# Reordered expert-gate summing and scatter schedule, rotated value-phase PSUM banks, later gate reloads, and an early Sqrt table load

A Trainium2 kernel in raw Bass, reviewed for correctness before it was run.

## The reference

~~~python
import math
import jax, jax.numpy as jnp
from jax import lax
import numpy as np
D_MODEL = 2048
BATCH = 1
SEQ = 512
DEPTH = 1
P_DIM = 256
CONV_CH = 1024
CONV_WIDTH = 31
ATTN_HEADS = 8
ATTN_HEAD_DIM = 64
ATTN_V_DIM = 2 * ATTN_HEAD_DIM
Q_BLOCK = 128
N_BRANCHES = 2
PEER_HEADS = 8
PEER_N_KEYS = 128
PEER_N_EXPERTS = PEER_N_KEYS * PEER_N_KEYS
PEER_KEY_DIM = 256
PEER_HALF = PEER_KEY_DIM // 2
PEER_TOPK = 16
TOKEN_BLOCK = 128
LN_EPS = 1e-5
ALPHA = (2.0 * DEPTH) ** 0.25
BETA = (8.0 * DEPTH) ** -0.25
COL_CONV = 2 * CONV_CH
COL_Q = ATTN_HEADS * 2 * ATTN_HEAD_DIM
COL_K = ATTN_HEADS * 2 * ATTN_HEAD_DIM
COL_V = ATTN_HEADS * ATTN_V_DIM
COL_GATE = N_BRANCHES * D_MODEL
IN_COLS = COL_CONV + COL_Q + COL_K + COL_V + COL_GATE
SPLITS = (COL_CONV, COL_CONV + COL_Q, COL_CONV + COL_Q + COL_K, COL_CONV + COL_Q + COL_K + COL_V)
kernel_name = "hybrid_conv_diffattn_peer_deepnorm"
def lambda_init(layer_idx):
    return 0.8 - 0.6 * math.exp(-0.3 * layer_idx)
def layer_norm(x, g, b):
    xf = x.astype(jnp.float32)
    mu = jnp.mean(xf, axis=-1, keepdims=True)
    var = jnp.mean(jnp.square(xf - mu), axis=-1, keepdims=True)
    return ((xf - mu) * lax.rsqrt(var + LN_EPS)).astype(x.dtype) * g + b
def rms_norm(x, g):
    xf = x.astype(jnp.float32)
    ms = jnp.mean(jnp.square(xf), axis=-1, keepdims=True)
    return (xf * lax.rsqrt(ms + LN_EPS)).astype(x.dtype) * g
def alibi_slopes():
    return jnp.asarray(2.0 ** (-8.0 * np.arange(1, ATTN_HEADS + 1) / ATTN_HEADS), dtype=jnp.float32)
def conformer_conv(a, dw_w, dw_b, ln_g, ln_b, w_pw):
    h = a[..., :CONV_CH] * jax.nn.sigmoid(a[..., CONV_CH:])
    h = lax.conv_general_dilated(
        h, dw_w.astype(h.dtype), window_strides=(1,), padding=[(CONV_WIDTH - 1, 0)],
        dimension_numbers=('NWC', 'WIO', 'NWC'), feature_group_count=CONV_CH) + dw_b
    h = layer_norm(h, ln_g, ln_b)
    h = jax.nn.silu(h)
    return h @ w_pw
def diff_attention(q, k, v, lam, lam_init, subln_g, w_o, slopes):
    B, S, _ = q.shape
    nb = S // Q_BLOCK
    scale = ATTN_HEAD_DIM ** -0.5
    qb = q.reshape(B, nb, Q_BLOCK, ATTN_HEADS, 2, ATTN_HEAD_DIM).transpose(1, 0, 3, 4, 2, 5)
    kh = k.reshape(B, S, ATTN_HEADS, 2, ATTN_HEAD_DIM).transpose(0, 2, 3, 1, 4)
    vh = v.reshape(B, S, ATTN_HEADS, ATTN_V_DIM).transpose(0, 2, 1, 3)
    kpos = jnp.arange(S)
    def block(args):
        qblk, bi = args
        s = jnp.einsum('bhmqd,bhmkd->bhmqk', qblk, kh).astype(jnp.float32) * scale
        qpos = bi * Q_BLOCK + jnp.arange(Q_BLOCK)
        dist = qpos[:, None] - kpos[None, :]
        bias = -slopes[:, None, None] * dist.astype(jnp.float32)[None]
        s = jnp.where((dist >= 0)[None, None, None], s + bias[None, :, None], -jnp.inf)
        pr = jax.nn.softmax(s, axis=-1)
        a = pr[:, :, 0] - lam * pr[:, :, 1]
        return jnp.einsum('bhqk,bhkv->bhqv', a.astype(vh.dtype), vh)
    o = lax.map(block, (qb, jnp.arange(nb)))
    o = o.transpose(1, 0, 3, 2, 4).reshape(B, S, ATTN_HEADS, ATTN_V_DIM)
    o = rms_norm(o, subln_g) * (1.0 - lam_init)
    return o.reshape(B, S, ATTN_HEADS * ATTN_V_DIM) @ w_o
def peer(x, w_q, sub_keys, u_tab, v_tab):
    B, S, D = x.shape
    xt = x.reshape((B * S) // TOKEN_BLOCK, TOKEN_BLOCK, D)
    def block(xb):
        q = (xb @ w_q).reshape(TOKEN_BLOCK, PEER_HEADS, 2, PEER_HALF)
        s = jnp.einsum('thcd,hcnd->thcn', q, sub_keys).astype(jnp.float32)
        vals, idx = lax.top_k(s, PEER_TOPK)
        cand = vals[:, :, 0, :, None] + vals[:, :, 1, None, :]
        cand_ids = idx[:, :, 0, :, None] * PEER_N_KEYS + idx[:, :, 1, None, :]
        best, pos = lax.top_k(cand.reshape(TOKEN_BLOCK, PEER_HEADS, PEER_TOPK * PEER_TOPK), PEER_TOPK)
        ids = jnp.take_along_axis(cand_ids.reshape(TOKEN_BLOCK, PEER_HEADS, PEER_TOPK * PEER_TOPK), pos, axis=-1)
        g = jax.nn.softmax(best, axis=-1)
        u = u_tab[ids]
        v = v_tab[ids]
        h = jax.nn.gelu(jnp.einsum('td,thkd->thk', xb, u))
        w = (g * h.astype(jnp.float32)).astype(xb.dtype)
        return jnp.einsum('thk,thkd->td', w, v)
    return lax.map(block, xt).reshape(B, S, D)
def setup_inputs(seed: int = 0) -> dict:
    key = jax.random.key(seed)
    ks = jax.random.split(key, 32)
    f32 = jnp.float32
    L, D = DEPTH, D_MODEL
    def nrm(k, shape, scale):
        return jax.random.normal(k, shape, f32) * scale
    w_in = jnp.concatenate([
        nrm(ks[2], (L, D, COL_CONV), D ** -0.5),
        nrm(ks[3], (L, D, COL_Q + COL_K), D ** -0.5),
        nrm(ks[4], (L, D, COL_V), BETA * D ** -0.5),
        nrm(ks[5], (L, D, COL_GATE), D ** -0.5),
    ], axis=-1)
    return {
        "x": nrm(ks[0], (BATCH, SEQ, D), 1.0),
        "p": nrm(ks[1], (DEPTH, BATCH, SEQ, P_DIM), 1.0),
        "w_in": w_in,
        "b_gate": nrm(ks[6], (L, COL_GATE), 0.02),
        "conv_dw_w": nrm(ks[7], (L, CONV_WIDTH, 1, CONV_CH), CONV_WIDTH ** -0.5),
        "conv_dw_b": nrm(ks[8], (L, CONV_CH), 0.02),
        "conv_ln_g": 1.0 + nrm(ks[9], (L, CONV_CH), 0.02),
        "conv_ln_b": nrm(ks[10], (L, CONV_CH), 0.02),
        "conv_w_out": nrm(ks[11], (L, CONV_CH, D), BETA * CONV_CH ** -0.5),
        "attn_lambda_q1": nrm(ks[12], (L, ATTN_HEAD_DIM), 0.1),
        "attn_lambda_k1": nrm(ks[13], (L, ATTN_HEAD_DIM), 0.1),
        "attn_lambda_q2": nrm(ks[14], (L, ATTN_HEAD_DIM), 0.1),
        "attn_lambda_k2": nrm(ks[15], (L, ATTN_HEAD_DIM), 0.1),
        "attn_subln_g": 1.0 + nrm(ks[16], (L, ATTN_V_DIM), 0.02),
        "attn_w_o": nrm(ks[17], (L, COL_V, D), BETA * COL_V ** -0.5),
        "w_out": nrm(ks[18], (L, D, D), BETA * D ** -0.5),
        "ln1_g": 1.0 + nrm(ks[19], (L, D), 0.02),
        "ln1_b": nrm(ks[20], (L, D), 0.02),
        "peer_w_q": nrm(ks[21], (L, D, PEER_HEADS * PEER_KEY_DIM), D ** -0.5),
        "peer_sub_keys": nrm(ks[22], (L, PEER_HEADS, 2, PEER_N_KEYS, PEER_HALF), PEER_HALF ** -0.5),
        "peer_u": nrm(ks[23], (L, PEER_N_EXPERTS, D), D ** -0.5),
        "peer_v": nrm(ks[24], (L, PEER_N_EXPERTS, D), BETA),
        "ln2_g": 1.0 + nrm(ks[25], (L, D), 0.02),
        "ln2_b": nrm(ks[26], (L, D), 0.02),
        "ple_w_proj": nrm(ks[27], (L, P_DIM, D), BETA * P_DIM ** -0.5),
        "ple_w_gate": nrm(ks[28], (L, D, D), D ** -0.5),
        "ple_b_gate": nrm(ks[29], (L, D), 0.02),
    }
def reference(x, p, w_in, b_gate, conv_dw_w, conv_dw_b, conv_ln_g, conv_ln_b, conv_w_out,
              attn_lambda_q1, attn_lambda_k1, attn_lambda_q2, attn_lambda_k2, attn_subln_g, attn_w_o,
              w_out, ln1_g, ln1_b, peer_w_q, peer_sub_keys, peer_u, peer_v, ln2_g, ln2_b,
              ple_w_proj, ple_w_gate, ple_b_gate):
    B, S, D = x.shape
    slopes = alibi_slopes()
    for i in range(DEPTH):
        lam_init = lambda_init(i)
        proj = x @ w_in[i]
        a_conv, q, k, v, g_logits = jnp.split(proj, SPLITS, axis=-1)
        y_conv = conformer_conv(a_conv, conv_dw_w[i], conv_dw_b[i], conv_ln_g[i], conv_ln_b[i], conv_w_out[i])
        lam = (jnp.exp(jnp.sum(attn_lambda_q1[i] * attn_lambda_k1[i]).astype(jnp.float32))
               - jnp.exp(jnp.sum(attn_lambda_q2[i] * attn_lambda_k2[i]).astype(jnp.float32)) + lam_init)
        y_attn = diff_attention(q, k, v, lam, lam_init, attn_subln_g[i], attn_w_o[i], slopes)
        gates = jax.nn.sigmoid(g_logits + b_gate[i]).reshape(B, S, N_BRANCHES, D)
        mixed = gates[:, :, 0] * y_conv + gates[:, :, 1] * y_attn
        x = layer_norm(ALPHA * x + mixed @ w_out[i], ln1_g[i], ln1_b[i])
        x = layer_norm(ALPHA * x + peer(x, peer_w_q[i], peer_sub_keys[i], peer_u[i], peer_v[i]), ln2_g[i], ln2_b[i])
        e = p[i] @ ple_w_proj[i]
        x = x + jax.nn.sigmoid(x @ ple_w_gate[i] + ple_b_gate[i]) * e
    return x
_drawn_inputs = setup_inputs
def setup_inputs(seed=0):
    import zlib
    import numpy as np
    out = dict(_drawn_inputs(seed))
    spreads = {}
    factors = {'b_gate': 5.839,
     'conv_dw_b': 3.31,
     'conv_ln_g': 4.55,
     'conv_ln_b': 5.011,
     'attn_lambda_q2': 6.65,
     'attn_subln_g': 3.994,
     'ln2_g': 2.843,
     'ln2_b': 3.023,
     'ple_b_gate': 8.0}
    for name, (base, spread) in spreads.items():
        noise = np.random.default_rng([zlib.crc32(name.encode()), seed]).standard_normal(out[name].shape)
        drawn = base * np.exp(spread * noise) if base else spread * noise
        out[name] = __import__('jax').numpy.asarray(drawn.astype(out[name].dtype))
    for name, factor in factors.items():
        out[name] = (out[name] * factor).astype(out[name].dtype)
    return out
~~~

## The kernel before

This version passed the check below.

Parts that the change does not touch are left out, as marked.

~~~python
from contextlib import ExitStack
import concourse.bass as bass
from concourse import mybir
P = 128
F32 = mybir.dt.float32
F32R = mybir.dt.float32r
U32 = mybir.dt.uint32
ALU = mybir.AluOpType
ACT = mybir.ActivationFunctionType
AX = mybir.AxisListType
D = 2048
T = 512
TT = T // P
KD = D // P
CH = 1024
NH = 8
W = 31
NK = 128
TOPK = 16
PH = 8
ALPHA = 2.0 ** 0.25
LAM0 = 0.2
EPS = 1e-5
# ... lines 24 to 27 left out
U4 = 2 * PH
U5 = 128
U6 = 128
U7 = 2
# ... lines 32 to 37 left out
B5 = B4 + 2 * U4
B6 = B5 + 2 * U5
B7 = B6 + 2 * U6
B8 = B7 + 2 * U7
NB = B8 + 2 * U8
NU = NB // 2
AHEAD = 4
FIRST_GATE_TAIL = 3 * NH
TD = T - P
NX = 32
TU = TD - NX
NJ = P // NX
NP = PH * TOPK
NRT = 6
PRE = 10
POST = PRE + 8 * NRT
RING = 4
NXP = NP // NJ
NUP = NXP + NP
NTG = 24
TILE_DOTS = [j % 4 != 3 for j in range(32)]
POST_DOTS = [j % 5 != 4 and j < 20 for j in range(4 * (64 - POST))]
assert sum(TILE_DOTS) == NTG and NTG * NRT + sum(POST_DOTS) == NUP and NTG % RING == 0
assert NTG < NXP <= 2 * NTG
PUTS = 3 * NP
PUT_ROW = [6 + 154 * j // PUTS for j in range(PUTS)]
SUM_BLOCKS = 204
LEAD = 2
DVE_LO = B5 + 4 * PRE
C_BIAS, C_LNG, C_LNB, C_SLOPE, NCPAR = W, W + 1, W + 2, W + 3, W + 5
V_LN1G, V_LN1B, V_LN2G, V_LN2B, V_PLEB, V_BG, V_SUB = 0, 16, 32, 48, 64, 80, 112
NPV = 113
def build(nc, ws, xT, pT, cpar, pvec, lamT, keysT, u_tab, v_tab, out):
    out2 = out.rearrange("b t d -> (b t) d")
    gate_sp = nc.dram_tensor("gate_spill", (2 * KD, P, T), F32).ap()
    eg_sp = nc.dram_tensor("expert_spill", (NK, P, 2, TD), F32).ap()
    eg_flat = eg_sp.rearrange("k p c (t o) -> (k p c t) o", o=1)
    with ExitStack() as ctx:
        def sem(name):
            return ctx.enter_context(nc.semaphore(name))
        KB = 1024
        base = 16512
        size = 212832 - 64
        ctx.enter_context(nc.sbuf_tensor("arena", [P, size // 4], F32))
        def at(name, offset, shape, dt=F32):
            n = 4
            for s in shape[1:]:
                n *= s
            assert offset + n <= size, (name, offset + n, size)
            return nc.alloc_sbuf_tensor_at(name, shape, dt, offset=base + offset)
        o_raw, o_whi, o_wlo, o_ahi, o_alo, o_r, o_s, o_c = [
            k * KB for k in (0, 16, 32, 48, 80, 112, 144, 176)]
        raw = at("raw", o_raw, [P, 2, 2, 1024])
        whi = at("whi", o_whi, [P, 4, 1024], F32R)
        wlo = at("wlo", o_wlo, [P, 4, 1024], F32R)
        ahi = at("ahi", o_ahi, [P, KD, T], F32R)
        alo = at("alo", o_alo, [P, KD, T], F32R)
# ... lines 95 to 127 left out
        sub8 = small("sub8", [P, 1])
        eps = small("eps", [P, 1])
        gcol = small("gcol", [P, TD // P])
        o_phase = c[0]
# ... lines 132 to 142 left out
        rrms = small("rrms", [P, TT])
        assert c[0] <= o_phase + 12 * KB
        acc = sc[:, 0]
        o_after_ln = o_phase + 12 * KB
# ... lines 147 to 151 left out
        zero = small("zero", [P, TD])
        assert c[0] <= size
        c[0] = o_s
        qT = small("qT", [P, T])
# ... lines 156 to 159 left out
        aT = small("aT", [P, 2, T])
        assert c[0] <= o_s + 16 * KB
        c[0] = o_phase
        sq = small("sq", [P, 2, T])
        std = small("std", [P, T])
        rstd = small("rstd", [P, T])
        nrm = small("nrm", [P, 2, T])
        assert c[0] <= o_after_ln
        c[0] = o_after_ln
        gl = small("gl", [P, 2, 2, T])
        mt = small("mt", [P, T])
        xr = small("xr", [P, 2, T])
        msum = small("msum", [P, T])
        assert c[0] <= size
        keys = at("keys", o_after_ln, [P, 2 * PH, NK])
        c[0] = o_phase
        s4 = small("s4", [P, TT, NK])
        s4b = small("s4b", [P, TT, NK])
        cand = small("cand", [P, TT, TOPK * TOPK])
        assert c[0] <= o_after_ln
        c[0] = o_after_ln + 8 * KB
        qs = small("qs", [P, 2, T])
        assert c[0] <= size
        c[0] = o_s
        top = small("top", [P, 2, TT, TOPK])
# ... lines 185 to 234 left out
        ps = [ctx.enter_context(nc.psum_tensor(f"bank{i}", [P, T], F32)) for i in range(4)]
        quad = ctx.enter_context(nc.psum_tensor("quad", [P, D], F32))
# ... lines 237 to 282 left out
        offs_ok = sem("offs_ok")
        sum_ok = sem("sum_ok")
        put = [sem(f"put{a}") for a in range(TD // P)]
        evac5 = sem("evac5")
        gelu_out = [sem("gelu_out0"), sem("gelu_out1")]
        hg_in = [sem(f"hg_in{i}") for i in range(2)]
# ... lines 289 to 303 left out
        yacc_used = sem("yacc_used")
        w_ok = sem("w_ok")
        evac6 = sem("evac6")
        p_in = sem("p_in")
# ... lines 308 to 316 left out
        def _(sp):
# ... lines 318 to 369 left out
                load_unit(B3 // 2 + U3 - 2 + s, s)
            def expert_loads(first, n):
                with sp.Fori(0, n) as i:
                    for s in range(2):
                        load_unit(2 * i + first + (B4 // 2 + s), s)
            def load_hg(k, s):
                k2 = sp.snap(k * 2)
                sp.dma_start(hg[:, s], eg_sp[bass.ds(k2, 2)].rearrange("k p c t -> p k c t")
                             ).then_inc(hg_in[s], 16)
            expert_loads(0, U4 // 2 + POST)
            for k in range(2 * (64 - POST)):
                load_unit(B5 // 2 + 2 * POST + k, k % 2)
                if k == 2:
                    sp.dma_start(pin[:], pT).then_inc(p_in, 16)
                if k == 6:
                    for a in range(TD // P):
                        sp.wait_ge(put[a], 16 * NP)
                    for s in range(2):
                        sp.wait_ge(gelu_out[s], 16 * 4)
                    for s in range(2):
                        load_hg(s, s)
                if k in (9, 10):
                    sp.wait_ge(w_ok, 2 * (k - 7) - 2)
                    load_hg(k - 7, k - 9)
            def group_loads(g, first=False, hg_pairs=4):
                for k in range(8):
                    if first and k in (0, 2):
                        for s in range(2):
                            sp.wait_ge(gelu_out[s], 16 * (6 if k == 0 else U5 // 2))
                    if first and k == 0:
                        for pair in range(2):
                            sp.wait_ge(w_ok, 6 + 2 * pair)
                            load_hg(4 + pair, pair)
                    load_unit(g * 8 + (B6 // 2 + k), k % 2)
                    if k % 2 == 1 and k // 2 < hg_pairs:
                        sp.wait_ge(w_ok, g * 8 + (8 + k + 1))
                        load_hg(sp.snap(g * 4 + (6 + k // 2)), k // 2 % 2)
            group_loads(0, first=True)
            with sp.Fori(1, 14) as g:
                group_loads(g)
            group_loads(14, hg_pairs=2)
            for k in range(8):
                load_unit(B6 // 2 + 15 * 8 + k, k % 2)
            with sp.Fori(0, (U7 + U8) // 2 - 1) as i:
                for s in range(2):
# ... lines 415 to 418 left out
        def _(pool):
            nc.gpsimd.memset(ones[:], 1.0)
            nc.gpsimd.memset(eps[:], EPS)
            nc.gpsimd.memset(zero[:], 0.0)
            nc.gpsimd.iota(gcol[:], [[P, TD // P]], base=TD, channel_multiplier=1,
# ... lines 424 to 428 left out
            nc.gpsimd.iota(nd[:], [[1, T]], base=-(T - P), channel_multiplier=-1,
                           allow_small_or_imprecise_dtypes=True)
            pool.drain()
            nc.gpsimd.affine_select(out=ident[:], in_=ident[:], compare_op=ALU.not_equal, fill=1.0,
                                    base=0, pattern=[[-1, P]], channel_multiplier=1)
            nc.gpsimd.affine_select(out=nd[:], in_=nd[:], compare_op=ALU.is_ge, fill=-1e30,
                                    base=T - P, pattern=[[-1, T]], channel_multiplier=1)
            pool.drain().then_inc(const_ok, 1)
            def lo_part(b, s):
                pool.wait_ge(hi_done, b + 1)
                nc.gpsimd.tensor_tensor(wlo[:, s], raw[:, s // 2, s % 2], whi[:, s].bitcast(F32),
                                        ALU.subtract).then_inc(lo_done, 1)
            def lo_parts(first, n):
                with pool.Fori(0, n // 4) as i:
                    for s in range(4):
                        lo_part(4 * i + (first + s), s)
            def spread_picks():
                pool.wait_ge(xsrc_ok, 1)
                for j in range(NJ):
                    pool.dma_start(xg[j * NX:(j + 1) * NX], xsrc[P - NX:P, :, j * NXP:(j + 1) * NXP]
                                   ).then_inc(xg_in, 16)
            def put_gate(a, n):
                if n == 0:
                    pool.wait_ge(offs_ok, 1)
                    pool.wait_ge(zero_out, 16 * NK // 4)
                pool.wait_ge(sum_ok, (n // TOPK * 2 + a) * TOPK + n % TOPK + 1 if a < 2 else 2 * NP + n + 1)
                if n % TOPK == 0 and n:
                    pool.wait_ge(put[a], 16 * n)
                nc.gpsimd.indirect_dma_start(
                    eg_flat, bass.IndirectOffsetOnAxis(ap=goff[:, a, n:n + 1], axis=0),
                    gval[:, a, n:n + 1], None).then_inc(put[a], 16)
            def extra_gates():
                pool.wait_ge(hx_w, 1)
                for j in range(NJ):
                    pool.dma_start(gone[P - NX:P, TU // P, j * NXP:(j + 1) * NXP],
                                   hx[j * NX:(j + 1) * NX]).then_inc(xw_in, 16)
            def put_gates(n):
                if n == 3 * NTG + RING:
                    extra_gates()
                for j in range(PUTS):
                    if PUT_ROW[j] == n:
                        if j < 2 * NP:
                            put_gate(j // TOPK % 2, j // (2 * TOPK) * TOPK + j % TOPK)
                        else:
                            put_gate(TU // P, j - 2 * NP)
            def gather_u():
                for n in range(NUP):
                    if n >= RING:
                        pool.wait_ge(rows_used, n - RING + 1)
                    at_col = xg[:, 0, n:n + 1].bitcast(U32) if n < NXP else idx[:, n - NXP:n - NXP + 1]
                    nc.gpsimd.indirect_dma_start(
                        urows[:, n % RING], None, u_tab,
                        bass.IndirectOffsetOnAxis(ap=at_col, axis=0)).then_inc(rows_in[n % RING], 16)
                    put_gates(n)
            def gather_v():
                pool.wait_ge(blk_done, B6)
                for n in range(NP):
                    if n >= RING:
                        pool.wait_ge(rows_used, NUP + n - RING + 1)
                    nc.gpsimd.indirect_dma_start(
                        vrows[:, n % RING], None, v_tab,
                        bass.IndirectOffsetOnAxis(ap=idx[:, n:n + 1], axis=0)).then_inc(rows_in[n % RING], 16)
            lo_parts(0, DVE_LO)
            spread_picks()
            pool.wait_ge(offs_ok, 1)
            pool.wait_ge(xg_in, 16 * NJ)
            gather_u()
            gather_v()
            pool.wait_ge(lo_done, B7)
            lo_parts(B7, NB - B7)
        @block.tensor
        def _(pe):
            def three(ps_out, hi, lo, xh, xl, first, last):
                pe.matmul(ps_out, hi, xh, start=first, stop=False)
                pe.matmul(ps_out, hi, xl, start=False, stop=False)
                return pe.matmul(ps_out, lo, xh, start=False, stop=last)
            def one_block(b, s, bank, half, wait_x=None, n=T):
                pe.wait_ge(lo_done, b + 1)
                for k in range(8):
                    kk = 8 * half + k
                    if wait_x is not None:
                        pe.wait_ge(wait_x, kk + 1)
                    t = slice(k * P, (k + 1) * P)
                    mm = three(ps[bank][:, 0:n], whi[:, s, t], wlo[:, s, t], ahi[:, kk, 0:n],
                               alo[:, kk, 0:n], kk == 0, kk == KD - 1)
                mm.then_inc(blk_done, 1)
# ... lines 515 to 517 left out
            def first_units(b, wait_x):
                for half in range(2):
                    pe.wait_ge(lo_done, b + half + 3)
                    for k in range(8):
                        pe.wait_ge(wait_x, 8 * half + k + 1)
                        t, kk = slice(k * P, (k + 1) * P), 8 * half + k
                        for u in range(2):
                            mm = three(ps[u][:], whi[:, 2 * u + half, t], wlo[:, 2 * u + half, t],
                                       ahi[:, kk], alo[:, kk], kk == 0, kk == KD - 1)
                            if k == 7 and u == 0:
                                mm.then_inc(blk_done, 1)
                mm.then_inc(blk_done, 2)
# ... lines 530 to 537 left out
            def scores(h, b):
                if b == 0:
                    pe.wait_ge(evac1, 8 * h + 4)
                else:
                    pe.wait_ge(s_free, 4 * h + b)
                for m in range(2):
# ... lines 544 to 574 left out
            def head(h, first=False):
                for n in range(16):
                    if n % 2 == 0:
                        pe.wait_ge(evac1, 8 * h + n // 2 + 1)
                    one_block(16 * h + n, n % 4, n // 2 % 2, n % 2,
                              wait_x=x_pair if first and n < 2 else None)
                    if n == 4:
                        scores(h, 0)
# ... lines 583 to 618 left out
            def branch_unit(j, s, wait_x=False):
                for half, (xh, xl) in enumerate(((swhi, swlo), (oThi, oTlo))):
                    pe.wait_ge(lo_done, 2 * j + (B2 + half + 1))
                    for k in range(8):
                        if wait_x and half == 0:
                            pe.wait_ge(ln[0]["lo_ok"], k + 1)
                        t = slice(k * P, (k + 1) * P)
                        w = 2 * s + half
                        mm = three(ps[w][:], whi[:, w, t], wlo[:, w, t], xh[:, k], xl[:, k], k == 0, k == 7)
                    mm.then_inc(blk_done, 1)
            pe.wait_ge(evac1, 2 + U1 + U1T)
# ... lines 630 to 636 left out
            def out_unit(j, s, first=False):
                if not first:
                    pe.wait_ge(res_ok, j - 1)
                for half in range(2):
                    one_block(2 * j + (B3 + half), 2 * s + half, s, half,
                              wait_x=mix_ok if first and s == 0 else None)
            pe.wait_ge(evac2, U2)
            out_unit(0, 0, first=True)
# ... lines 645 to 656 left out
            def query_pair(i, second=False):
                for s in range(2):
                    for half in range(2):
                        one_block(4 * i + (B4 + 2 * s + half), 2 * s + half, s, half)
                        if second and s == 0 and half == 0:
                            pe.wait_ge(sc_free, 1)
                            key_scores(0, 0)
                        if half == 0:
                            pe.wait_ge(sc_free, 2 * i + s)
                            key_scores(2 * i + (s - 1), 1 - s)
# ... lines 667 to 673 left out
            def expert_step(i):
                for s in range(2):
                    pe.wait_ge(evac5, i * 2 + (s + 1))
                    for half in range(2):
                        one_block(i * 4 + (B5 + 2 * s + half), 2 * s + half, s, half, n=TU)
            pe.wait_ge(evac4, U4)
            pe.wait_ge(sc_free, U4)
            key_scores(U4 - 1, 1)
            expert_step(0)
            pe.wait_ge(x1e_ok, 1)
            for k in range(KD):
                mm = pe.transpose(quad[:, k * P:(k + 1) * P], x1e[:, k, TD:T], ident[:])
            mm.then_inc(x1e_full, 1)
            expert_step(1)
            pe.wait_ge(x1e_ok, 2)
            for k in range(KD):
                mm = pe.transpose(quad[:, k * P:(k + 1) * P], res[:, k, TD:T], ident[:])
            mm.then_inc(x1t_full, 1)
            with pe.Fori(2, 64) as i:
                expert_step(i)
            def value_group(g, q):
                for u in range(8):
                    pe.wait_ge(evac6, g * 8 + (u + 1))
                    for half in range(2):
                        b, s = g * 16 + (B6 + 2 * u + half), 2 * (u % 2) + half
                        pe.wait_ge(lo_done, b + 1)
                        for k in range(8):
                            if u == 0 and half == 0:
                                pe.wait_ge(w_ok, g * 8 + (k + 1))
                            t = slice(k * P, (k + 1) * P)
                            mm = three(ps[s][:, 0:TD], whi[:, s, t], wlo[:, s, t],
                                       xwhi[q][:, k], xwlo[q][:, k], k == 0, k == 7)
                        mm.then_inc(blk_done, 1)
            pe.wait_ge(evac5, 2 + U5)
            with pe.Fori(0, 8) as i:
                for q in range(2):
                    value_group(2 * i + q, q)
            def project(n, first_bank, after=None):
                pe.wait_ge(lo_done, B7 + n + 1)
                for j in range(4):
                    if n == 1:
                        pe.wait_ge(yacc_used, j + 1)
                    for k in range(2):
                        t = slice((2 * j + k) * P, (2 * j + k + 1) * P)
                        mm = three(ps[first_bank + j][:], whi[:, n, t], wlo[:, n, t],
                                   phi[:, k], plo[:, k], k == 0, k == 1)
                    if j == 1 and after is not None:
                        after()
                mm.then_inc(blk_done, 1)
            def mean_of_x2():
                pe.wait_ge(evac7, 8)
                norm_mean(2, msum2)
            pe.wait_ge(evac6, 2 + U6)
            pe.wait_ge(p_ok, 1)
            project(0, 0)
            pe.wait_ge(yacc_ok, 1)
            for q in range(4):
                for k in range(4):
                    d = slice((4 * q + k) * P, (4 * q + k + 1) * P)
                    mm = pe.transpose(ps[4 + q][:, k * P:(k + 1) * P], yacc[:, d], ident[:])
            mm.then_inc(yacc_full, 1)
            project(1, 4)
# ... lines 736 to 746 left out
            def ple_pair(i, second=False):
                for s in range(2):
                    pe.wait_ge(evac8, 2 * i + (s - 1))
                    for half in range(2):
                        one_block(4 * i + (B8 + 2 * s + half), 2 * s + half, s, half)
                        if second and s == 0:
                            turn_y(half, half)
                        elif half == 0:
                            turn_y(2 * i + (s - 1), 1 - s)
            first_units(B8, ln[2]["lo_ok"])
            pe.wait_ge(evac7, KD)
            ple_pair(1, second=True)
            with pe.Fori(2, U8 // 2) as i:
                ple_pair(i)
            turn_y(U8 - 1, 1)
        @block.scalar
        def _(act):
            def hi_part(b, s, unit=None):
                nxt = b + AHEAD
                act.wait_ge(blk_done, b + 1)
                act.wait_ge(raw_in[s // 2], unit)
                act.activation(whi[:, s], raw[:, s // 2, s % 2], ACT.Copy).then_inc(hi_done, 1)
            def step(b, s):
                hi_part(b, s, (b - s) * 4 + 32)
            def norm_squares(i, n, src):
                for k in range(n):
                    act.wait_ge(ln[i]["cent"], k + 1)
                    if k >= 2:
                        act.wait_ge(ln[i]["sqr_used"], k - 1)
                    act.activation(sq[:, k % 2], src[:, k], ACT.Square).then_inc(ln[i]["sqr"], 1)
                act.wait_ge(ln[i]["sqr_used"], n)
                act.activation(std[:], ps_o[:], ACT.Sqrt, bias=eps[:], scale=1.0 / (n * P)
                               ).then_inc(ln[i]["std_ok"], 1)
            def norm_affine(i, n, dst, hi, func, gain, bias, between=None):
                for k in range(n):
                    if between is not None:
                        between(k)
                    act.wait_ge(ln[i]["scaled"], k + 1)
                    act.activation(dst[:, k], nrm[:, k % 2], func, bias=bias(k), scale=gain(k)
                                   ).then_inc(ln[i]["affine"], 1)
                    act.drain()
                    act.activation(hi[:, k], dst[:, k], ACT.Copy).then_inc(ln[i]["hi_ok"], 1)
            act.sem_inc(evac1, 2)
            act.sem_inc(evac5, 2)
            act.sem_inc(yn_ok, 2)
            act.wait_ge(lam_sum, 1)
            act.activation(lame[:], ps_x[:, 0:2], ACT.Exp).then_inc(lam_exp, 1)
            for s in range(4):
# ... lines 795 to 799 left out
                act.wait_ge(raw_in[s // 2], 16)
                act.activation(whi[:, s], raw[:, s // 2, s % 2], ACT.Copy).then_inc(hi_done, 1)
            act.wait_ge(setup_ok, 1)
            def softmax_exp(h, b):
# ... lines 804 to 809 left out
            def take_aT(h, b):
                act.wait_ge(t_full, 4 * h + b + 1)
                n = (b + 1) * P
                act.copy(aT[:, b % 2, 0:n], ps_t[b % 2][:, 0:n]).then_inc(aT_ok, 1)
            def take_gate(g, bank, slot):
                act.activation(gout[:, slot], ps[bank][:], ACT.Sigmoid, bias=pv[:, bass.ds(g + V_BG, 1)]
                               ).then_inc(evac1, 1)
                act.drain()
# ... lines 818 to 823 left out
            def head(h, first=False):
                for n in range(16):
                    step(16 * h + n, n % 4)
                    if n == 4 and not first:
                        take_o(h - 1)
                    if n == 1:
                        act.mul(qT[:], ps[0][:], 0.125).then_inc(evac1, 1)
                    if n == 3:
                        act.copy(kT[:], ps[1][:]).then_inc(evac1, 1)
                    if n == 5:
                        act.copy(vT[:], ps[0][:]).then_inc(evac1, 1)
                        softmax_exp(h, 0)
                    if n == 6:
                        act.wait_ge(vtr_full, h + 1)
                        act.copy(vn[:].rearrange("p a b -> p (a b)"), ps_o[:]).then_inc(vn_ok, 1)
                    if n == 7:
                        act.copy(glu[:, W - 1:], ps[1][:]).then_inc(evac1, 1)
                        softmax_exp(h, 1)
                    if n == 8:
                        take_aT(h, 0)
                    if n == 9:
                        act.activation(sg[:], ps[0][:], ACT.Sigmoid).then_inc(evac1, 1)
                        act.drain().then_inc(sg_ok, 1)
                        softmax_exp(h, 2)
# ... lines 848 to 861 left out
                    if n == 14:
# ... lines 863 to 868 left out
                        act.drain()
                        act.activation(rms[:], ssq[:], ACT.Sqrt, bias=eps[:], scale=1.0 / P
                                       ).then_inc(rms_ok, 1)
                    if n == 15:
# ... lines 873 to 896 left out
            with act.Fori(0, PH) as i:
                for s in range(4):
                    step(4 * i + (B4 + s), s)
                    if s % 2 == 1:
                        act.copy(qs[:, s // 2], ps[s // 2][:]).then_inc(evac4, 1)
            def expert_step(i, first=False):
                for s in range(4):
                    step(i * 4 + (B5 + s), s)
                    if s % 2 == 1:
# ... lines 906 to 908 left out
                        else:
                            act.activation(hst[:, u, TU:TD], ones[:, 0:NX], ACT.Copy)
                        act.activation(hst[:, u, 0:TU], ps[u][:, 0:TU], ACT.Gelu_apprx_tanh).then_inc(evac5, 1)
                        act.drain()
                        act.dma_start(eg_sp[i * 2 + u, :, 0], hst[:, u]).then_inc(gelu_out[u], 16)
            act.copy(x1e[:, :, TD:T].rearrange("p k (j t) -> p k j t", j=NJ),
                     res[:, :, TU:TD].unsqueeze(2).broadcast_to((P, KD, NJ, NX))).then_inc(x1e_ok, 1)
            expert_step(0, first=True)
            act.wait_ge(x1e_full, 1)
# ... lines 918 to 933 left out
            def take_e(n, first_bank):
                for j in range(4):
                    act.copy(eT[:, 4 * n + j], ps[first_bank + j][:]).then_inc(evac7, 1)
            for n in range(3):
                step(B7 + n, n)
# ... lines 939 to 972 left out
        def _(dve):
# ... lines 974 to 1071 left out
            with dve.Fori(0, U2 // 2) as i:
                for s in range(2):
                    dve.wait_ge(gl_in[s], 32 * i + 32)
                    dve.wait_ge(blk_done, 4 * i + (B2 + 2 * s + 2))
                    dve.tensor_tensor(gl[:, s, 0], gl[:, s, 0], ps[2 * s][:], ALU.mult)
                    dve.tensor_tensor(gl[:, s, 1], gl[:, s, 1], ps[2 * s + 1][:], ALU.mult).then_inc(evac2, 1)
                    dve.drain()
                    dve.tensor_tensor(mt[:], gl[:, s, 0], gl[:, s, 1], ALU.add)
# ... lines 1080 to 1084 left out
            def residual_pair(i, first=False):
                for s in range(2):
# ... lines 1087 to 1091 left out
                    if first and s == 0:
                        dve.tensor_copy(msum[:], res[:, 0])
                    else:
                        dve.tensor_tensor(msum[:], msum[:], res[:, 2 * i + s], ALU.add)
            residual_pair(0, first=True)
# ... lines 1097 to 1171 left out
            dve.drain()
            mine = TU // P
            assert TU % P == P - NX
            dve.scalar_tensor_tensor(idf[:], i1n[:, mine].rearrange("p h k -> p (h k)"), float(NK),
                                     i2n[:, mine].rearrange("p h k -> p (h k)"), ALU.mult, ALU.add)
# ... lines 1177 to 1188 left out
                dve.tensor_scalar(gflat[:, a], gflat[:, a], 2.0 * TD, gcol[:, a:a + 1], ALU.mult, ALU.add)
            dve.drain()
            dve.tensor_copy(goff[:].rearrange("p a n -> p (a n)"), gflat[:].rearrange("p a n -> p (a n)"))
            dve.drain().then_inc(offs_ok, 1)
            dve.wait_ge(xg_in, 16 * NJ)
            def lo_part(b, s):
                dve.wait_ge(hi_done, b + 1)
                dve.tensor_tensor(wlo[:, s], raw[:, s // 2, s % 2], whi[:, s].bitcast(F32),
                                  ALU.subtract).then_inc(lo_done, 1)
            def dot(n, m, s):
                dve.wait_ge(rows_in[s], 16 * m + 16)
                dve.scalar_tensor_tensor(urows[:, s], urows[:, s], 1.0, quad[:], ALU.mult, ALU.mult,
                                         accum_out=hd[:, bass.ds(n, 1)]).then_inc(rows_used, 1)
            def extra_dot(n):
                dve.wait_ge(rows_in[n % RING], 16 * (n // RING) + 16)
                rows = urows[:, n % RING].rearrange("p (k d) -> p k d", k=KD)
                dve.scalar_tensor_tensor(rows, rows, 1.0, x1e[:, :, TD:T], ALU.mult, ALU.mult,
                                         accum_out=hx[:, n:n + 1]).then_inc(rows_used, 1)
                if n == NXP - 1:
                    dve.drain().then_inc(hx_ok, 1)
            def sum_gate(j):
                if j < 2 * NP:
                    a, n = j // TOPK % 2, j // (2 * TOPK) * TOPK + j % TOPK
                else:
                    a, n = TU // P, j - 2 * NP
                if j == 2 * NP:
                    dve.wait_ge(xw_in, 16 * NJ)
                here = slice(0, n // TOPK * TOPK + TOPK)
                dve.scalar_tensor_tensor(same[:, j % 2, here], gflat[:, a, here], gflat[:, a, n:n + 1], gone[:, a, here],
                                         ALU.is_equal, ALU.mult, accum_out=gval[:, a, n:n + 1]
                                         ).then_inc(sum_ok, 1)
            def sum_gates(block):
                dve.drain()
                for j in range(PUTS * block // SUM_BLOCKS, min(PUTS, PUTS * (block + 1) // SUM_BLOCKS)):
                    sum_gate(j)
            def expert_tile(t, extra=False):
                n = 0
                def next_dot():
                    nonlocal n
                    if extra and NTG * t + n < NXP:
                        extra_dot(NTG * t + n)
                    else:
                        dot(NTG * t + (n - NXP), NTG // RING * t + n // RING, n % RING)
                    n += 1
                for j, with_dot in enumerate(TILE_DOTS):
                    lo_part(32 * t + (DVE_LO + LEAD + j), (j + LEAD) % 4)
                    sum_gates(32 * t + j)
# ... lines 1236 to 1258 left out
            def expert_weights(g, k, q):
# ... lines 1260 to 1266 left out
                dve.tensor_tensor(xwlo[q][:, k], wt[:], xwhi[q][:, k].bitcast(F32), ALU.subtract
                                  ).then_inc(w_ok, 1)
            def add_rows(n, m, s, first=False):
                dve.drain()
                dve.wait_ge(rows_in[s], 16 * m + (16 + 16 * NUP // RING))
                w = hd[:, bass.ds(n, 1)]
                if first:
                    dve.tensor_scalar(yacc[:], vrows[:, s], w, None, ALU.mult).then_inc(rows_used, 1)
                else:
                    dve.scalar_tensor_tensor(yacc[:], vrows[:, s], w, yacc[:], ALU.mult, ALU.add
                                             ).then_inc(rows_used, 1)
# ... lines 1278 to 1281 left out
            lo_part(B6 + 3, 3)
            dve.wait_ge(blk_done, B6)
            dve.wait_ge(p_in, 16)
            dve.tensor_copy(phi[:], pin[:])
            dve.drain()
            dve.tensor_tensor(plo[:], pin[:], phi[:].bitcast(F32), ALU.subtract).then_inc(p_ok, 1)
            dve.wait_ge(hd_gelu, 1)
            dve.tensor_tensor(hd[:], hd[:], gd[:], ALU.mult)
            def add_values(g, q, first=False, last=False):
                for u in range(8):
                    ahead = not last or u < 6
                    if not last:
                        if u == 0:
                            expert_weights(g + 1, 0, 1 - q)
                        if u < 7:
                            expert_weights(g + 1, u + 1, 1 - q)
                    if ahead:
                        lo_part(g * 16 + (B6 + 2 * u + 4), 2 * u % 4)
                    dve.wait_ge(blk_done, g * 16 + (B6 + 2 * u + 2))
                    for n in range(2):
                        r = res[:, 2 * u + n, 0:TD]
                        p = ps[2 * (u % 2) + n][:, 0:TD]
                        if first:
                            ad = dve.scalar_tensor_tensor(r, r, ALPHA, p, ALU.mult, ALU.add)
                        else:
                            ad = dve.tensor_tensor(r, r, p, ALU.add)
                    ad.then_inc(evac6, 1)
                    if last:
                        for n in range(2):
                            dve.drain()
                            if u == 0 and n == 0:
                                dve.tensor_copy(msum2[:, 0:TD], res[:, 0, 0:TD])
                            else:
                                dve.tensor_tensor(msum2[:, 0:TD], msum2[:, 0:TD], res[:, 2 * u + n, 0:TD], ALU.add)
                    if first:
                        for n in range(max(0, 2 * (u - 3)), 2 * (u - 2) if 3 <= u < 7 else 0):
                            add_rows(n, n // RING, n % RING, first=(n == 0))
                    else:
                        add_rows(8 * g + u, 2 * g + u // RING, u % RING)
                    if ahead:
                        lo_part(g * 16 + (B6 + 2 * u + 5), (2 * u + 1) % 4)
            add_values(0, 0, first=True)
            add_values(1, 1)
# ... lines 1325 to 1331 left out
            for q in range(4):
                r = res[:, 4 * q:4 * q + 4, TD:T]
                ya = dve.scalar_tensor_tensor(r, r, ALPHA, ps[4 + q][:].rearrange("p (k t) -> p k t", k=4),
                                              ALU.mult, ALU.add)
                ya.then_inc(yacc_used, 1)
# ... lines 1337 to 1348 left out
def kernel(**inputs):
# ... lines 1350 to 1365 left out
    ws = np.concatenate(heads + [gates[FIRST_GATE_TAIL:], branch, units(a["w_out"][0]),
                                 units(a["peer_w_q"][0]), u, vv, wp, units(a["ple_w_gate"][0])])
    assert ws.shape == (NU, P, 2, 1024)
    slopes = 2.0 ** (-8.0 * np.arange(1, NH + 1) / NH)
    def chunks(x):
# ... lines 1371 to 1390 left out
    args = [nc.dram_tensor(n, x.shape, F32, kind="ExternalInput").ap() for n, x in arrays.items()]
    args.append(nc.dram_tensor("y", (1, T, D), F32, kind="ExternalOutput").ap())
# ... lines 1393 to 1396 left out
~~~

## The change

The expert-gate sums and scatters are to finish earlier: 384 puts are spread over 140 gather rows and 184 DVE blocks, and the third token tile's heads are interleaved with the last heads of the first two through one shared `PUT_ORDER`. The value phase starts on PSUM banks 2 and 3, so its first unit need not wait for the last expert gelus on banks 0 and 1. Two gate reloads on the SP queue move one weight unit later, so they hold up the weight stream less. A one-column Sqrt before each layer norm brings in the activation table while ScalarE would otherwise be idle.

~~~diff
--- before.py
+++ after.py
@@ -59,10 +59,15 @@
 POST_DOTS = [j % 5 != 4 and j < 20 for j in range(4 * (64 - POST))]
 assert sum(TILE_DOTS) == NTG and NTG * NRT + sum(POST_DOTS) == NUP and NTG % RING == 0
 assert NTG < NXP <= 2 * NTG
 PUTS = 3 * NP
-PUT_ROW = [6 + 154 * j // PUTS for j in range(PUTS)]
-SUM_BLOCKS = 204
+PUT_ROW = [6 + 140 * j // PUTS for j in range(PUTS)]
+SUM_BLOCKS = 184
+PUT_HEADS = [(a, h) for h in range(6) for a in (0, 1)]
+PUT_HEADS += [(2, 0), (0, 6), (2, 1), (1, 6), (2, 2), (0, 7), (2, 3), (1, 7), (2, 4), (2, 5), (2, 6), (2, 7)]
+PUT_ORDER = [(a, h * TOPK + k) for a, h in PUT_HEADS for k in range(TOPK)]
+assert sorted(PUT_ORDER) == [(a, n) for a in range(TD // P) for n in range(NP)]
+FIRST_EXTRA = PUT_ORDER.index((2, 0))
 LEAD = 2
 DVE_LO = B5 + 4 * PRE
 C_BIAS, C_LNG, C_LNB, C_SLOPE, NCPAR = W, W + 1, W + 2, W + 3, W + 5
 V_LN1G, V_LN1B, V_LN2G, V_LN2B, V_PLEB, V_BG, V_SUB = 0, 16, 32, 48, 64, 80, 112
@@ -387,11 +392,11 @@
                     for s in range(2):
                         sp.wait_ge(gelu_out[s], 16 * 4)
                     for s in range(2):
                         load_hg(s, s)
-                if k in (9, 10):
-                    sp.wait_ge(w_ok, 2 * (k - 7) - 2)
-                    load_hg(k - 7, k - 9)
+                if k in (10, 11):
+                    sp.wait_ge(w_ok, 2 * (k - 8) - 2)
+                    load_hg(k - 8, k - 10)
             def group_loads(g, first=False, hg_pairs=4):
                 for k in range(8):
                     if first and k in (0, 2):
                         for s in range(2):
@@ -450,9 +455,9 @@
             def put_gate(a, n):
                 if n == 0:
                     pool.wait_ge(offs_ok, 1)
                     pool.wait_ge(zero_out, 16 * NK // 4)
-                pool.wait_ge(sum_ok, (n // TOPK * 2 + a) * TOPK + n % TOPK + 1 if a < 2 else 2 * NP + n + 1)
+                pool.wait_ge(sum_ok, PUT_ORDER.index((a, n)) + 1)
                 if n % TOPK == 0 and n:
                     pool.wait_ge(put[a], 16 * n)
                 nc.gpsimd.indirect_dma_start(
                     eg_flat, bass.IndirectOffsetOnAxis(ap=goff[:, a, n:n + 1], axis=0),
@@ -466,12 +471,9 @@
                 if n == 3 * NTG + RING:
                     extra_gates()
                 for j in range(PUTS):
                     if PUT_ROW[j] == n:
-                        if j < 2 * NP:
-                            put_gate(j // TOPK % 2, j // (2 * TOPK) * TOPK + j % TOPK)
-                        else:
-                            put_gate(TU // P, j - 2 * NP)
+                        put_gate(*PUT_ORDER[j])
             def gather_u():
                 for n in range(NUP):
                     if n >= RING:
                         pool.wait_ge(rows_used, n - RING + 1)
@@ -695,17 +697,19 @@
                 for u in range(8):
                     pe.wait_ge(evac6, g * 8 + (u + 1))
                     for half in range(2):
                         b, s = g * 16 + (B6 + 2 * u + half), 2 * (u % 2) + half
+                        bank = 2 * ((u + 1) % 2) + half
+                        if u == 1 and half == 0:
+                            pe.wait_ge(evac5, 2 + U5)
                         pe.wait_ge(lo_done, b + 1)
                         for k in range(8):
                             if u == 0 and half == 0:
                                 pe.wait_ge(w_ok, g * 8 + (k + 1))
                             t = slice(k * P, (k + 1) * P)
-                            mm = three(ps[s][:, 0:TD], whi[:, s, t], wlo[:, s, t],
+                            mm = three(ps[bank][:, 0:TD], whi[:, s, t], wlo[:, s, t],
                                        xwhi[q][:, k], xwlo[q][:, k], k == 0, k == 7)
                         mm.then_inc(blk_done, 1)
-            pe.wait_ge(evac5, 2 + U5)
             with pe.Fori(0, 8) as i:
                 for q in range(2):
                     value_group(2 * i + q, q)
             def project(n, first_bank, after=None):
@@ -768,8 +772,9 @@
                 act.activation(whi[:, s], raw[:, s // 2, s % 2], ACT.Copy).then_inc(hi_done, 1)
             def step(b, s):
                 hi_part(b, s, (b - s) * 4 + 32)
             def norm_squares(i, n, src):
+                act.activation(std[:, 0:1], eps[:], ACT.Sqrt)
                 for k in range(n):
                     act.wait_ge(ln[i]["cent"], k + 1)
                     if k >= 2:
                         act.wait_ge(ln[i]["sqr_used"], k - 1)
@@ -1206,13 +1211,10 @@
                                          accum_out=hx[:, n:n + 1]).then_inc(rows_used, 1)
                 if n == NXP - 1:
                     dve.drain().then_inc(hx_ok, 1)
             def sum_gate(j):
-                if j < 2 * NP:
-                    a, n = j // TOPK % 2, j // (2 * TOPK) * TOPK + j % TOPK
-                else:
-                    a, n = TU // P, j - 2 * NP
-                if j == 2 * NP:
+                a, n = PUT_ORDER[j]
+                if j == FIRST_EXTRA:
                     dve.wait_ge(xw_in, 16 * NJ)
                 here = slice(0, n // TOPK * TOPK + TOPK)
                 dve.scalar_tensor_tensor(same[:, j % 2, here], gflat[:, a, here], gflat[:, a, n:n + 1], gone[:, a, here],
                                          ALU.is_equal, ALU.mult, accum_out=gval[:, a, n:n + 1]
@@ -1299,9 +1301,9 @@
                         lo_part(g * 16 + (B6 + 2 * u + 4), 2 * u % 4)
                     dve.wait_ge(blk_done, g * 16 + (B6 + 2 * u + 2))
                     for n in range(2):
                         r = res[:, 2 * u + n, 0:TD]
-                        p = ps[2 * (u % 2) + n][:, 0:TD]
+                        p = ps[2 * ((u + 1) % 2) + n][:, 0:TD]
                         if first:
                             ad = dve.scalar_tensor_tensor(r, r, ALPHA, p, ALU.mult, ALU.add)
                         else:
                             ad = dve.tensor_tensor(r, r, p, ALU.add)
~~~

## The check

The check is the build for the chip, then a run in the instruction-level simulator with its race detector on. The run must end, and the outputs must be finite and agree with the reference within bounds. The ways it can end:

A. it passes
B. a data race: two accesses to the same memory (SBUF, PSUM or DRAM) that nothing orders, a PSUM bank conflict among them
C. a semaphore race: a wait that different increments can meet, or an increment or clear that is not ordered with a wait and can change what the wait sees
D. deadlock or hang: instructions wait on each other for ever, whether the build finds the cycle, the simulator stops, or the run times out
E. NaN or inf turns up in an output or on the way
F. wrong values: finite, but they differ from the reference by more than the check allows
G. a read of memory that was never written or still holds another tile's data, or an access out of bounds
H. the build refuses the kernel: no space, an operand or instruction that the hardware rules do not allow, or a check of the builder such as low-precision accumulation
I. the chip stops the program with an error

## The review, before the run

**Gate schedule: DVE sums, Pool gathers and extra gates (least trusted).** Three waits meet here.

- Pool gathers row n after `pool.wait_ge(rows_used, n - RING + 1)`.
- Pool issues the only increments of `xw_in` in `extra_gates()`, at `n == 3 * NTG + RING`, which is row 76. The change leaves that line alone.
- DVE waits `xw_in >= 16 * NJ` at `j == FIRST_EXTRA`.

`FIRST_EXTRA` is now 12 heads × 16 = 192; it was 256. `sum_gates(block)` starts at `384 * block // 184`, and block 92 starts at exactly 192. Block 92 is tile 2, j = 28.

Dots completed before that point: 48 in tiles 0 and 1, plus 21 in tile 2 (j = 0..27 without j % 4 == 3). That gives `rows_used` = 69. If the hidden lines ran the dot before the sums, it would be 70.

With 69 rows used, Pool can gather row 72. Row 73 needs 70 and row 76 needs 73. The dot that makes `rows_used` 73 is row 72, at block 96, four blocks after the DVE wait.

So DVE waits on `xw_in` for DMAs that Pool has not issued, and Pool waits on `rows_used` from dots that DVE has not reached. The assert `NTG * NRT + sum(POST_DOTS) == NUP` leaves no other dots to raise the count. `t` must be a Python integer, since `sum_gates` passes it to `range`, so no runtime reordering helps.

The old numbers worked. j = 256 fell in block 256 × 204 / 384 = 136, with 102 dots done, so row 76 was long past. The new put row for j = 192 is 6 + 70 = 76, which looks aligned with `extra_gates`. But the sums run about nine blocks ahead of the puts.

**Other put and sum counts.** Put j needs its sum before the dot of row `PUT_ROW[j] + 1`. The sum is near block 0.479j and that dot near block 9.3 + 0.486j, so ordinary puts do not block. `PUT_ORDER` is used on both sides, so `sum_ok` counts match. Heads rise within each `a`, so `put[a] >= 16 * n` still orders overlapping scatters. Blocks past 184 give empty ranges. The last put is at row 145 of 160.

**PSUM banks in the value phase.** PE and DVE both use `2 * ((u + 1) % 2)`. Eight units per group keep the parity across groups. Unit n waits `evac6 >= n + 1`, which with the two initial credits implied by the final `2 + U6` means unit n−2 is evacuated. Expert steps use banks 0 and 1, and u = 1 waits `evac5 >= 2 + U5`. Banks 2 and 3 were last used, if at all, by key scores. Their apparent reader, DVE, precedes its own `lo_done` and `w_ok` increments that u = 0 awaits. Safe, including against same-bank PE/ACT collisions.

**hg reloads.** k = 10 and 11 give the same `w_ok` thresholds, 2 and 4, and the same slots. The old order required chunks 0 and 1 before unit 10 was loaded, so the later `w_ok` wait adds no cycle. The hg(2) load now also follows unit 10. DVE must not want chunk 4 before unit 10's low part; the hidden post loop decides that, and it is probably fine.

**Dummy Sqrt.** It writes `std[:, 0:1]` before ScalarE waits on `cent`. `std` starts 4 KB into `o_phase`, shared with attention-phase buffers whose layout is hidden. For norm 0, a late DVE read or gate-spill DMA could overlap it: a real but unproved race. For norm 1 the old reader of `std` is already ordered through `scaled`. The value is overwritten by the full-width Sqrt, so numerics are unaffected. `eps` has been initialised.

**Shapes, numerics, space.** No new tensors or dtypes. Summation prefixes `here` are unchanged per (a, n), so values would match.

Chances: A 6%, B 10%, C 2%, D 77%, E 1%, F 2%, G 1%, H 1%, I 0%.

Forecast: D.

## The result

The version failed with a data race.

~~~text
RaceCondition: Single-core race (core 0)
WRITE(same_149) without proper synchronization with prior op WRITE(same_149) which is DVE instruction #1428, but this WRITE is only synchronized with DVE instructions through #1427.
Prior Instruction I-9738 : DVE TensorScalarPtr out=[dt.float32@same_149_set:[[256, 128], [1, 16]], dt.float32@gval_146_set+134:[[384, 128], [1, 1]]] in=[dt.float32@gflat_147_set+128:[[384, 128], [1, 16]], dt.float32@gflat_147_set+134:[[384, 128], [1, 1]], dt.float32@gone_148_set+128:[[384, 128], [1, 16]]] op0=AluOpType.is_equal reverse0=False op1=AluOpType.mult reverse1=False apply_transpose=False is_tensor_scalar_addr=False is_scalar_tensor_tensor=True is_tensor_tensor_scan=False negate_second_output=False  update:S[sum_ok]++1
Current Instruction I-9740 : DVE TensorScalarPtr out=[dt.float32@same_149_set:[[256, 128], [1, 16]], dt.float32@gval_146_set+136:[[384, 128], [1, 1]]] in=[dt.float32@gflat_147_set+128:[[384, 128], [1, 16]], dt.float32@gflat_147_set+136:[[384, 128], [1, 1]], dt.float32@gone_148_set+128:[[384, 128], [1, 16]]] op0=AluOpType.is_equal reverse0=False op1=AluOpType.mult reverse1=False apply_transpose=False is_tensor_scalar_addr=False is_scalar_tensor_tensor=True is_tensor_tensor_scan=False negate_second_output=False  update:S[sum_ok]++1
~~~

## The repair

A later version passed the same check. Against the failing version:

~~~diff
--- before.py
+++ after.py
@@ -56,20 +56,20 @@
 NUP = NXP + NP
 NTG = 24
 TILE_DOTS = [j % 4 != 3 for j in range(32)]
 POST_DOTS = [j % 5 != 4 and j < 20 for j in range(4 * (64 - POST))]
 assert sum(TILE_DOTS) == NTG and NTG * NRT + sum(POST_DOTS) == NUP and NTG % RING == 0
 assert NTG < NXP <= 2 * NTG
 PUTS = 3 * NP
 PUT_ROW = [6 + 140 * j // PUTS for j in range(PUTS)]
 SUM_BLOCKS = 184
-PUT_HEADS = [(a, h) for h in range(6) for a in (0, 1)]
-PUT_HEADS += [(2, 0), (0, 6), (2, 1), (1, 6), (2, 2), (0, 7), (2, 3), (1, 7), (2, 4), (2, 5), (2, 6), (2, 7)]
+PUT_HEADS = [(a, h) for h in range(7) for a in (0, 1)]
+PUT_HEADS += [(2, 0), (0, 7), (2, 1), (1, 7)] + [(2, h) for h in range(2, 8)]
 PUT_ORDER = [(a, h * TOPK + k) for a, h in PUT_HEADS for k in range(TOPK)]
 assert sorted(PUT_ORDER) == [(a, n) for a in range(TD // P) for n in range(NP)]
 FIRST_EXTRA = PUT_ORDER.index((2, 0))
 LEAD = 2
 DVE_LO = B5 + 4 * PRE
 C_BIAS, C_LNG, C_LNB, C_SLOPE, NCPAR = W, W + 1, W + 2, W + 3, W + 5
 V_LN1G, V_LN1B, V_LN2G, V_LN2B, V_PLEB, V_BG, V_SUB = 0, 16, 32, 48, 64, 80, 112
 NPV = 113
 def build(nc, ws, xT, pT, cpar, pvec, lamT, keysT, u_tab, v_tab, out):
@@ -212,19 +212,19 @@
         idx = small("idx", [P, NP], U32)
         hd = small("hd", [P, NP])
         xg = small("xg", [P, 2, NXP])
         hx = small("hx", [P, NXP])
         goff = small("goff", [P, TD // P, NP], U32)
         gval = small("gval", [P, TD // P, NP])
         o_route = c[0]
         gflat = small("gflat", [P, TD // P, NP])
         gone = small("gone", [P, TD // P, NP])
-        same = small("same", [P, 2, NP])
+        same = small("same", [P, 3, NP])
         xsrc = small("xsrc", [P, 2, NP])
         c[0] = o_route
         hg = small("hg", [P, 2, 2, 2, TD])
         wt = small("wt", [P, TD])
         o_route_end = c[0]
         c[0] = max(c[0], o_after_ln + 8 * KB)
         hst = small("hst", [P, 2, TD])
         msum2 = at("msum2", c[0] - 3 * KB, [P, T])
         o_p = c[0]
@@ -395,23 +395,22 @@
                         load_hg(s, s)
                 if k in (10, 11):
                     sp.wait_ge(w_ok, 2 * (k - 8) - 2)
                     load_hg(k - 8, k - 10)
             def group_loads(g, first=False, hg_pairs=4):
                 for k in range(8):
                     if first and k in (0, 2):
                         for s in range(2):
                             sp.wait_ge(gelu_out[s], 16 * (6 if k == 0 else U5 // 2))
-                    if first and k == 0:
-                        for pair in range(2):
-                            sp.wait_ge(w_ok, 6 + 2 * pair)
-                            load_hg(4 + pair, pair)
                     load_unit(g * 8 + (B6 // 2 + k), k % 2)
+                    if first and k < 2:
+                        sp.wait_ge(w_ok, 6 + 2 * k)
+                        load_hg(4 + k, k)
                     if k % 2 == 1 and k // 2 < hg_pairs:
                         sp.wait_ge(w_ok, g * 8 + (8 + k + 1))
                         load_hg(sp.snap(g * 4 + (6 + k // 2)), k // 2 % 2)
             group_loads(0, first=True)
             with sp.Fori(1, 14) as g:
                 group_loads(g)
             group_loads(14, hg_pairs=2)
             for k in range(8):
                 load_unit(B6 // 2 + 15 * 8 + k, k % 2)
@@ -1210,19 +1209,19 @@
                 dve.scalar_tensor_tensor(rows, rows, 1.0, x1e[:, :, TD:T], ALU.mult, ALU.mult,
                                          accum_out=hx[:, n:n + 1]).then_inc(rows_used, 1)
                 if n == NXP - 1:
                     dve.drain().then_inc(hx_ok, 1)
             def sum_gate(j):
                 a, n = PUT_ORDER[j]
                 if j == FIRST_EXTRA:
                     dve.wait_ge(xw_in, 16 * NJ)
                 here = slice(0, n // TOPK * TOPK + TOPK)
-                dve.scalar_tensor_tensor(same[:, j % 2, here], gflat[:, a, here], gflat[:, a, n:n + 1], gone[:, a, here],
+                dve.scalar_tensor_tensor(same[:, j % 3, here], gflat[:, a, here], gflat[:, a, n:n + 1], gone[:, a, here],
                                          ALU.is_equal, ALU.mult, accum_out=gval[:, a, n:n + 1]
                                          ).then_inc(sum_ok, 1)
             def sum_gates(block):
                 dve.drain()
                 for j in range(PUTS * block // SUM_BLOCKS, min(PUTS, PUTS * (block + 1) // SUM_BLOCKS)):
                     sum_gate(j)
             def expert_tile(t, extra=False):
                 n = 0
                 def next_dot():
@@ -1277,22 +1276,18 @@
                 else:
                     dve.scalar_tensor_tensor(yacc[:], vrows[:, s], w, yacc[:], ALU.mult, ALU.add
                                              ).then_inc(rows_used, 1)
             for k in range(8):
                 expert_weights(0, k, 0)
                 if k >= 5:
                     lo_part(B6 + k - 5, k - 5)
             lo_part(B6 + 3, 3)
             dve.wait_ge(blk_done, B6)
-            dve.wait_ge(p_in, 16)
-            dve.tensor_copy(phi[:], pin[:])
-            dve.drain()
-            dve.tensor_tensor(plo[:], pin[:], phi[:].bitcast(F32), ALU.subtract).then_inc(p_ok, 1)
             dve.wait_ge(hd_gelu, 1)
             dve.tensor_tensor(hd[:], hd[:], gd[:], ALU.mult)
             def add_values(g, q, first=False, last=False):
                 for u in range(8):
                     ahead = not last or u < 6
                     if not last:
                         if u == 0:
                             expert_weights(g + 1, 0, 1 - q)
                         if u < 7:
@@ -1309,18 +1304,23 @@
                             ad = dve.tensor_tensor(r, r, p, ALU.add)
                     ad.then_inc(evac6, 1)
                     if last:
                         for n in range(2):
                             dve.drain()
                             if u == 0 and n == 0:
                                 dve.tensor_copy(msum2[:, 0:TD], res[:, 0, 0:TD])
                             else:
                                 dve.tensor_tensor(msum2[:, 0:TD], msum2[:, 0:TD], res[:, 2 * u + n, 0:TD], ALU.add)
+                    if first and u == 7:
+                        dve.wait_ge(p_in, 16)
+                        dve.tensor_copy(phi[:], pin[:])
+                        dve.drain()
+                        dve.tensor_tensor(plo[:], pin[:], phi[:].bitcast(F32), ALU.subtract).then_inc(p_ok, 1)
                     if first:
                         for n in range(max(0, 2 * (u - 3)), 2 * (u - 2) if 3 <= u < 7 else 0):
                             add_rows(n, n // RING, n % RING, first=(n == 0))
                     else:
                         add_rows(8 * g + u, 2 * g + u // RING, u % RING)
                     if ahead:
                         lo_part(g * 16 + (B6 + 2 * u + 5), (2 * u + 1) % 4)
             add_values(0, 0, first=True)
             add_values(1, 1)
~~~

## Which parts matter

Each of these was run through the same check:

- the repair without its part at lines 404 to 409 (from `if first and k == 0:`) of the failing version: passed the check
- the repair without its part at lines 1286 to 1289 (from `dve.wait_ge(p_in, 16)`) of the failing version: passed the check
- only the part of the repair at lines 1219 to 1219 (from `dve.scalar_tensor_tensor(same[:, j % 2, here], gflat[:, a, here], gfla`) of the failing version: was refused by the build ("IndexError: index 2 for dimension 1 is out of range [0, 2) for [128, 2, 128]. Note bass does not support negative indexing. /   line 1245, in _: expert_tile(0, extra=True) /   line 1237, in expert_tile: sum_gates(32 * t + j)")
- the repair without its part at lines 65 to 66 (from `PUT_HEADS = [(a, h) for h in range(6) for a in (0, 1)]`) of the failing version: deadlocked ("DeadlockException: Deadlock detected! / simulate(): machine quiescent with 45 timeline(s) still parked — deadlock: /   core 0 I-10273: parked on SemWait { wait: SyncWait { sync_type: semaphore, id: 202, ant_name: Some("xw_in"), wait_mode: sem_ge_imm, wait_value: Some(64), wait_reg: None }, receive_overhead_ns: 7 }")
- the repair without its part at lines 221 to 221 (from `same = small("same", [P, 2, NP])`) of the failing version: was refused by the build ("IndexError: index 2 for dimension 1 is out of range [0, 2) for [128, 2, 128]. Note bass does not support negative indexing. /   line 1244, in _: expert_tile(0, extra=True) /   line 1236, in expert_tile: sum_gates(32 * t + j)")
- the repair without its part at lines 1318 to 1318 (from `if first:`) of the failing version: deadlocked ("DeadlockException: Deadlock detected! / simulate(): machine quiescent with 10 timeline(s) still parked — deadlock: /   core 0 I-12089: parked on SemWait { wait: SyncWait { sync_type: semaphore, id: 211, ant_name: Some("yacc_full"), wait_mode: sem_ge_imm, wait_value: Some(1), wait_reg: None }, receive_overhead_ns: 7 }")

## Why

**The fault.** `same` is a scratch output of the gate sums, declared in the failing version as `same = small("same", [P, 2, NP])` and indexed by `j % 2`. Inside one block nothing orders the sums against each other. The only fence is the `dve.drain()` at the head of `sum_gates(block)`. Two slots are therefore enough only while a block holds at most two sums.

The change set `SUM_BLOCKS` from 204 to 184. Sums per block went from 384/204 = 1.88, at most two, to 384/184 = 48/23 = 2.09. Now 16 of the 184 blocks hold three.

The first of these is block 11, which runs from 384 × 11 // 184 = 22 to 384 × 12 // 184 = 25, so j = 22, 23, 24. Sums 22 and 24 both write slot 0 with no drain between them.

The message names this pair. Its `gval` offsets are +134 and +136. With 128 columns per `a`, these are a = 1, n = 6 and n = 8. `PUT_HEADS` opens with (0, 0), (1, 0), so they are j = 16 + 6 = 22 and j = 16 + 8 = 24. Both outputs are `same` at offset 0, 16 wide, and one instruction number (I-9739) lies between them. The drain at the head of block 11 covers only what came before j = 22, which fits "only synchronized with DVE instructions through #1427".

**A second fault behind it.** `FIRST_EXTRA` was 192, which falls in block 92. There DVE waits for `xw_in >= 64`. In DVE code order, the dots that raise `rows_used` to 73 come after that wait. Pool issues the `xw_in` DMAs in `extra_gates()` at row 76, after waiting for `rows_used >= 73`, and DVE has done only 69 or 70 dots. The simulator raised the race at block 11, long before block 92.

**The repair.**

- `same` with three slots and `j % 3` belong together. The two runs that had `j % 3` on a two-slot tile were refused by the build with an IndexError. Three slots with `j % 2` kept was not run, but sums 22 and 24 would still share slot 0. With at most three sums between drains, no slot repeats. This removes the unordered overlap itself and does not merely hide it.
- The new `PUT_HEADS` moves `FIRST_EXTRA` to 14 × 16 = 224, in block 107 (tile 3, j = 11). By then 72 + 9 = 81 dots are done, past the 73 that row 76 needs. The repair without this part deadlocked on `xw_in` at 64, so this part cures the second fault. It has no bearing on the race, since j = 22 and 24 are the same sums in both orders.
- The move of the `hg` loads in `group_loads` is unrelated: the repair passed without it.
- The move of the `phi`/`plo` split is unrelated too. Leaving the old copy in place as well passed. Dropping only the new copy deadlocked, which follows from the repair having removed the old copy: nothing then raises `p_ok`, and PE waits on it ahead of `project(0, 0)` and the transposes that raise `yacc_full`.

**Not settled.** The three needed parts alone, without the two moves, were not run. Neither was the failing version with only the `same` lines fixed; the `PUT_HEADS` run implies it would stop on `xw_in`. Raising `SUM_BLOCKS` to 192, so that no block holds three sums, would also remove the race by the arithmetic; it would also move the sums later against the puts, so those waits would need a recount. It was not run.

## On a chip

Harm from the race itself is unlikely: both writes are discarded elementwise products, the printed code takes only `accum_out` into `gval`, and no printed line reads `same`, though lines left out could. The Trainium skill's VectorE page measures stale same-engine reads after writes, and no such read of `same` is printed here. The `xw_in` deadlock behind it would hang a chip as well, since it rests only on the code's semaphore counts.

## The review in hindsight

The review forecast D. The deadlock it worked out is real: with the race fixed and `PUT_HEADS` left as it was, the simulator parked on `xw_in` at 64. It was not the first failure, and the run ended at the first.

What was missing is a check of `same` under the new schedule. The closing line on shapes is true as far as it goes: "No new tensors or dtypes. Summation prefixes `here` are unchanged per (a, n), so values would match." It covers shapes and values, not whether the unchanged two slots still suffice. The review used `384 * block // 184` to find block 92, but never asked how many values of j one block holds.

The code showed it: `same[:, j % 2, here]` uses two slots, the only drain in `sum_gates` is at its head, and 384/184 exceeds 2 where 384/204 did not. Block 11 holds 22, 23 and 24, 81 blocks before the wait that the review found.

Its race suspicion went to the dummy Sqrt on `std`. The repair leaves that line in place and passed, so that suspicion was not borne out. The rotated PSUM banks, which it called safe, and the later `hg` reloads, which it called probably fine, also stand unchanged in the repair that passed.

## What to carry to other kernels

When a change alters how many operations fall between two fences, recount every rotating scratch buffer against the largest batch: where nothing else orders the uses, the slot count must be at least the largest number of uses between two fences, which for an even split like this one is the ceiling of the density. A write-only scratch output of DVE counts too, because the race detector also checks write against write between two DVE instructions, as the message shows. After finding one fault, place it in execution order and look for an earlier one, since a schedule change can break two things at once.
